# A change to a kernel

A Trainium2 kernel in Tile. Each change is traced through the code before it is run; then its result is given, and at the end why.

## The inputs

From the reference program:

~~~python
D_MODEL = 1024
BATCH = 1
SEQ = 1024
DEPTH = 1
GRID_W = 64
CTX_LEN = 256
MLSTM_HEADS = 4
MLSTM_DH = 128
MLSTM_W = MLSTM_HEADS * MLSTM_DH
MLSTM_CHUNK = 64
QK_CONV = 3
N_GATES = 4 * MLSTM_HEADS
ATTN_HEADS = 8
KV_HEADS = 2
ATTN_DH = 64
ATTN_W = ATTN_HEADS * ATTN_DH
KV_W = KV_HEADS * ATTN_DH
GQA_GROUP = ATTN_HEADS // KV_HEADS
WINDOW = 128
ATTN_BLOCK = 128
ROPE_BASE = 10000.0
ROPE_AXIS_PAIRS = ATTN_DH // 4
MIX_W = MLSTM_W + ATTN_W
IN_SPLITS = (2 * MLSTM_W, 3 * MLSTM_W, 4 * MLSTM_W, 4 * MLSTM_W + N_GATES,
             4 * MLSTM_W + N_GATES + ATTN_W, 4 * MLSTM_W + N_GATES + ATTN_W + KV_W)
IN_COLS = 4 * MLSTM_W + N_GATES + ATTN_W + 2 * KV_W
D_FF = 2816
FFN_CONV = 3
EPS = 1e-6
kernel_name = 'hymba_mlstm_swa_convglu_dit'
_drawn_inputs = setup_inputs
def setup_inputs(seed: int = 0) -> dict:
    key = jax.random.key(seed)
    ks = jax.random.split(key, 20)
    nrm = lambda k, shape, s: jax.random.normal(k, shape, jnp.float32) * s
    f_bias = jnp.linspace(3.0, 6.0, MLSTM_HEADS, dtype=jnp.float32)
    zero_h = jnp.zeros((MLSTM_HEADS,), jnp.float32)
    gate_base = jnp.stack([zero_h, f_bias, zero_h, f_bias]).reshape(-1)
    return {
        'x': nrm(ks[0], (BATCH, SEQ, D_MODEL), 1.0),
        'c': nrm(ks[1], (BATCH, D_MODEL), 1.0),
        'ctx': nrm(ks[2], (BATCH, CTX_LEN, D_MODEL), 1.0),
        'c_ctx': nrm(ks[3], (D_MODEL,), 1.0),
        'w_ada': nrm(ks[4], (DEPTH, D_MODEL, 6 * D_MODEL), 0.5 * D_MODEL ** -0.5),
        'b_ada': nrm(ks[5], (DEPTH, 6 * D_MODEL), 0.02),
        'norm_mix': 1.0 + nrm(ks[6], (DEPTH, D_MODEL), 0.02),
        'norm_ffn': 1.0 + nrm(ks[7], (DEPTH, D_MODEL), 0.02),
        'w_in': nrm(ks[8], (DEPTH, D_MODEL, IN_COLS), D_MODEL ** -0.5),
        'gate_b': gate_base[None, :] + nrm(ks[9], (DEPTH, N_GATES), 0.1),
        'qk_conv_w': nrm(ks[10], (DEPTH, QK_CONV, 2 * MLSTM_W), QK_CONV ** -0.5),
        'qk_conv_b': nrm(ks[11], (DEPTH, 2 * MLSTM_W), 0.02),
        'mlstm_norm': 1.0 + nrm(ks[12], (DEPTH, MLSTM_W), 0.02),
        'attn_sink': nrm(ks[13], (DEPTH, ATTN_HEADS), 0.5),
        'w_out': nrm(ks[14], (DEPTH, MIX_W, D_MODEL), MIX_W ** -0.5),
        'w_up': nrm(ks[15], (DEPTH, D_MODEL, 2 * D_FF), D_MODEL ** -0.5),
        'ffn_conv_w': nrm(ks[16], (DEPTH, FFN_CONV, D_FF), FFN_CONV ** -0.5),
        'ffn_conv_b': nrm(ks[17], (DEPTH, D_FF), 0.02),
        'w_down': nrm(ks[18], (DEPTH, D_FF, D_MODEL), D_FF ** -0.5),
        'final_norm': 1.0 + nrm(ks[19], (D_MODEL,), 0.02),
    }
def setup_inputs(seed=0):
    import zlib
    import numpy as np
    out = dict(_drawn_inputs(seed))
    spreads = {}
    factors = {'ctx': 3.172,
     'norm_mix': 8.0,
     'norm_ffn': 8.0,
     'qk_conv_b': 173.944,
     'mlstm_norm': 32.398,
     'attn_sink': 8.0,
     'ffn_conv_b': 23.414,
     'final_norm': 22.655}
    for name, (base, spread) in spreads.items():
        noise = np.random.default_rng([zlib.crc32(name.encode()), seed]).standard_normal(out[name].shape)
        drawn = base * np.exp(spread * noise) if base else spread * noise
        out[name] = jnp.asarray(drawn.astype(out[name].dtype))
    for name, factor in factors.items():
        out[name] = (out[name] * factor).astype(out[name].dtype)
    return out
~~~

## The kernel

This version passes the check below. Parts that the changes do not touch are left out, as marked.

~~~python
import collections
from contextlib import ExitStack
import numpy as np
import concourse.bass as bass
import concourse.tile as tile
from concourse import mybir
F32 = mybir.dt.float32
F32R = mybir.dt.float32r
BF16 = mybir.dt.bfloat16
AF = mybir.ActivationFunctionType
ALU = mybir.AluOpType
AX = mybir.AxisListType
PSUM = bass.MemoryType.PSUM
DRAM = bass.MemoryType.DRAM
P = 128
D = 1024
KT = D // P
SEQ = 1024
CTX = 256
NL = SEQ // P
NC = CTX // P
NCH = NL + NC
# ... lines 23 to 28 left out
NF = FF // P
# ... lines 30 to 32 left out
XW = 272
PB = 6
# ... lines 35 to 50 left out
MV = ((1, 3), (1, 3), (1, 3))
DB = 2
RB1 = 1
RB = 4
# ... lines 55 to 69 left out
def build(tc, I, out, dbg=None):
    nc = tc.nc
    dbg = dbg or {}
    V, S, G, T = nc.vector, nc.scalar, nc.gpsimd, nc.tensor
    top = ExitStack()
# ... lines 75 to 95 left out
    kvp = top.enter_context(tc.tile_pool(name="kvp", bufs=1, space=DRAM))
# ... lines 97 to 100 left out
    x2_d = [kvp.tile([P, D], F32, name=f"x2_d{b}") for b in range(NL)]
# ... lines 102 to 107 left out
    hps = [rstk.enter_context(tc.tile_pool(name="hp0", bufs=1, side="right")),
           p1.enter_context(tc.tile_pool(name="hp1", bufs=1))]
    hl_ = lambda n: [hps[n].tile([P, KT, 512], F32R, name=f"hl{n}{i}", tag=f"hl{n}{i}") for i in range(2)]
    hl = [hl_(0)]
    cstk = ExitStack()
    sr = cstk.enter_context(tc.tile_pool(name="sr", bufs=2, side="right"))
# ... lines 114 to 120 left out
    st = p1.enter_context(tc.tile_pool(name="st", bufs=2))
    def load_split(src, w, rawf=None, split=True, alloc=True, now=range(2)):
        room = lambda: [st.tile([P, KT, XW], F32R, name=n, tag=n)[:].rearrange("p a b -> p (a b)")[:, :KT * w]
                        .rearrange("p (k f) -> p k f", k=KT) for n in ("wh", "wl")]
        hi, lo = room() if alloc else (None, None)
        raws = {}
        def load(q):
            raws[q] = rawf() if rawf else sr.tile([P, 4, XW], F32, name="wr", tag="wr")
            nc.sync.dma_start(raws[q][:, :, :w], src[:, 4 * q:4 * q + 4, :])
        def cut(q):
            ks, raw = slice(4 * q, 4 * q + 4), raws[q]
# ... lines 132 to 140 left out
        def rest(qs=range(2)):
            nonlocal hi, lo
            if hi is None:
                hi, lo = room()
            for q in qs:
                cut(q)
            return hi, lo
        rest.load = load
# ... lines 149 to 151 left out
    pk = pkk.enter_context(tc.tile_pool(name="pk", bufs=1, space=PSUM))
    pl = plk.enter_context(tc.tile_pool(name="pl", bufs=4, space=PSUM))
# ... lines 154 to 172 left out
    V.tensor_scalar(out=spc("qkc", 0, 32), in0=spc("qkc", 0, 32), scalar1=0.5, scalar2=None, op0=ALU.mult)
# ... lines 174 to 176 left out
    V.tensor_reduce(out=sel[:], in_=ident[:].rearrange("p (g v) -> p v g", g=4)[:, 0:2], axis=AX.X, op=ALU.add)
    S.activation(spc("c4", 0, 4 * KT), spc("c4", 0, 4 * KT), AF.Silu)
    V.tensor_reduce(out=spc("c", 0, 4), in_=ident[:].rearrange("p (q v) -> p q v", q=4), axis=AX.X, op=ALU.add)
    xis, pts = {}, {}
    def x_load(c):
        xis[c] = xin.tile([P, D], F32, name="xi", tag="xi")
        src = I["ctx"][c * P:(c + 1) * P, :] if c < NC else I["x"][(c - NC) * P:(c - NC + 1) * P, :]
# ... lines 184 to 189 left out
        V.tensor_scalar(out=xi[:], in0=xi[:], scalar1=rstd[:, c:c + 1], scalar2=None, op0=ALU.mult)
    def x_trans(c, qs=range(2)):
        xi = xis[c]
        for q in qs:
            pts[c, q] = pl.tile([P, 4, P], F32, name="pt", tag="l")
# ... lines 195 to 204 left out
    def ada_load(n, q, cut=1):
        if n == 3:
            wt = st.tile([P, KT, XW], F32R, name="wt", tag=("wh", "wl")[q])
# ... lines 208 to 218 left out
    def ada_mm(n, q):
        if q == 0:
            if n in (0, 1):
                pas[-1] = pk.tile([P, SEQ], F32, name="pa", tag="pp")
            pas[n] = pas[-1][:, 512 * (n // 2):512 * (n // 2) + 512]
        pa, wa = pas[n], wps.pop((n, q))
# ... lines 225 to 235 left out
        V.tensor_tensor(out=dst[:, k4], in0=pm[:, 0:8].rearrange("p (j c) -> p j c", j=4),
                        in1=bc(spc(("bsh_a", "bsc_a")[n // 2], 4 * half, 4), 2), op=ALU.add)
# ... lines 238 to 240 left out
    hn = [0]
    def modulate(half, grp, ks=range(4)):
        t0, w, j, dst = ((0, 256, 1, hc), (256, 512, 0, hl[0]), (768, 512, 0, hl[-1]))[grp]
        hhs = {}
        kts = [4 * half + k for k in ks]
        kts.sort(key=lambda kt: kt % 4 not in MV[grp])
        for kt in kts:
            hhs[kt] = ym[:, 3 + hn[0] % HB, :w]
            hn[0] += 1
            eng = V if kt % 4 in MV[grp] else G
            eng.tensor_scalar(out=hhs[kt], in0=xT[:, kt, t0:t0 + w], scalar1=modG[:, kt, j:j + 1],
                              scalar2=modS[:, kt, j:j + 1], op0=ALU.mult, op1=ALU.add)
        for kt in kts:
# ... lines 254 to 258 left out
        T.matmul(ps, st_hi, mv_hi, start=first, stop=False)
        T.matmul(ps, st_hi, mv_lo, start=False, stop=False)
        T.matmul(ps, st_lo, mv_hi, start=False, stop=last)
# ... lines 262 to 268 left out
        V.tensor_tensor(out=sv(dst), in0=sv(dst), in1=sv(ta[:])[:, :, ::-1], op=ALU.add)
# ... lines 270 to 277 left out
        for kt in kts:
# ... lines 279 to 281 left out
        V.tensor_tensor(out=gates[:, c, :], in0=px[:, 0:16], in1=rwc("gate_b"), op=ALU.add)
# ... lines 283 to 293 left out
        for _ in range(n):
# ... lines 295 to 383 left out
        V.tensor_scalar(out=rwc("gain"), in0=rwc("gain"), scalar1=0.5, scalar2=None, op0=ALU.mult)
# ... lines 385 to 409 left out
    order = (list(range(NCH)), [1, 0] + list(range(NCH - 1, NC - 1, -1)))
# ... lines 411 to 416 left out
        V.scalar_tensor_tensor(out=fl(e_), in0=fl(z), scalar=-1.0, in1=fl(z), op0=ALU.mult, op1=ALU.min)
        S.activation(fl(e_), fl(e_), AF.Exp)
        V.tensor_scalar(out=fl(u_), in0=fl(e_), scalar1=2.0, scalar2=None, op0=ALU.add)
        V.reciprocal(fl(u_), fl(u_))
        V.tensor_tensor(out=fl(e_), in0=fl(e_), in1=fl(u_), op=ALU.mult)
        V.tensor_tensor(out=fl(u_), in0=fl(e_), in1=fl(e_), op=ALU.mult)
        V.tensor_scalar(out=fl(pz), in0=fl(u_), scalar1=1.0 / 15, scalar2=None, op0=ALU.mult)
        for k in (13, 11, 9, 7, 5, 3):
            V.scalar_tensor_tensor(out=fl(pz), in0=fl(pz), scalar=1.0 / k, in1=fl(u_), op0=ALU.add, op1=ALU.mult)
        V.scalar_tensor_tensor(out=fl(pz), in0=fl(pz), scalar=1.0, in1=fl(e_), op0=ALU.add, op1=ALU.mult)
        V.tensor_scalar(out=fl(z), in0=fl(z), scalar1=0.0, scalar2=None, op0=ALU.min)
        V.scalar_tensor_tensor(out=fl(lf), in0=fl(pz), scalar=-2.0, in1=fl(z), op0=ALU.mult, op1=ALU.add)
# ... lines 429 to 435 left out
        V.tensor_tensor(out=fl(a_), in0=fl(li), in1=fl(cum), op=ALU.subtract)
# ... lines 437 to 443 left out
        V.tensor_scalar(out=dg[:, 0], in0=ident[:40, :40], scalar1=cm[:, 0, P - 1:P], scalar2=None, op0=ALU.mult)
        V.tensor_scalar(out=dg[:, 1], in0=ident[:40, :40], scalar1=cm[:, 1, 0:1], scalar2=None, op0=ALU.mult)
# ... lines 446 to 458 left out
        V.tensor_tensor(out=fl(M_), in0=fl(m0), in1=fl(cmx), op=ALU.max)
        V.tensor_tensor(out=fl(gi), in0=fl(m0), in1=fl(M_), op=ALU.subtract)
        S.activation(fl(gi), fl(gi), AF.Exp)
        V.scalar_tensor_tensor(out=fl(gfl), in0=fl(cum), scalar=-1.0, in1=fl(M_), op0=ALU.mult, op1=ALU.subtract)
        V.tensor_scalar(out=fl(gfl), in0=fl(gfl), scalar1=88.0, scalar2=None, op0=ALU.min)
        S.activation(fl(gfl), fl(gfl), AF.Exp)
        V.tensor_tensor(out=fl(gw), in0=fl(a_), in1=fl(me), op=ALU.subtract)
        S.activation(fl(gw), fl(gw), AF.Exp)
        V.tensor_scalar(out=fl(gw), in0=fl(gw), scalar1=float(DH) ** -0.5, scalar2=None, op0=ALU.mult)
        V.tensor_tensor(out=fl(gd), in0=fl(m0), in1=fl(me), op=ALU.subtract)
# ... lines 469 to 491 left out
    def dense(h, wkq, wvo, kT, qT, va):
# ... lines 493 to 498 left out
        def kq(which):
            pp = pk.tile([P, SEQ], F32, name="pp", tag="pp")
# ... lines 501 to 503 left out
            parts = ((0, 0), (1, 0), (0, 1))
# ... lines 505 to 532 left out
        for kt in range(KT):
# ... lines 534 to 558 left out
    def mlstm(h, kT, qT, va):
# ... lines 560 to 590 left out
        prev = None
        for i, c in enumerate(order[1][:-1]):
# ... lines 593 to 609 left out
            prev = nx
# ... lines 611 to 633 left out
        def first(c):
# ... lines 635 to 641 left out
        def second(c):
# ... lines 643 to 658 left out
            def rest():
                S.activation(hid[:, b], nm[:, 0, 0:DH], AF.Copy, scale=dn[:, 0:1])
                V.scalar_tensor_tensor(out=hid[:, b], in0=nm[:, 1, 0:DH], scalar=dn[:, 1:2], in1=hid[:, b],
                                       op0=ALU.mult, op1=ALU.add)
                yield
                S.activation(nm[:, 0, 0:DH], hid[:, b], AF.Square, accum_out=hss[:, b:b + 1])
                yield
# ... lines 666 to 690 left out
        for _ in tail:
# ... lines 692 to 708 left out
    def ada_second():
# ... lines 710 to 726 left out
        prev = None
        for i, (n, r) in enumerate(pieces):
            w2 = tiles.pop(i)
# ... lines 730 to 736 left out
            if r == 3 and n:
                total(n - 1, prev)
            prev = acc if r == R4 - 1 else prev
# ... lines 740 to 742 left out
        total(1, prev)
    def row(i):
        return row_d[8 * i:8 * i + 8, :].rearrange("(o a) b -> o (a b)", o=1).broadcast_to([P, D])
    def kprep(c):
# ... lines 747 to 754 left out
        hi, lo = (kT2[i][:, :, c * P:(c + 1) * P] for i in range(2))
        S.copy(hi, pv)
        V.tensor_tensor(out=lo, in0=pv, in1=hi.bitcast(F32), op=ALU.subtract)
    def qproj(i, b):
        px = pd.tile([P, 512], F32, name="px", tag="d")
        for kt in range(KT):
# ... lines 761 to 764 left out
        if i == 0:
            zs.append(pq.tile([P, 2, 2 * P], F32, name="z", tag="p_", bufs=PB, padded_shape=[P, 2, 321]))
        rotate(zs[b][:, i], px[:, :256], 4, b)
    def qtrans(i, b):
# ... lines 769 to 771 left out
        V.scalar_tensor_tensor(out=qs[:, :, 1], in0=qh, scalar=float(ADH) ** -0.5, in1=qs[:, :, 0].bitcast(F32),
                               op0=ALU.mult, op1=ALU.subtract)
# ... lines 774 to 778 left out
        S.copy(QT[:], pt[:].rearrange("p (j q) -> p j q", j=4))
        nc.sync.dma_start(q_d[b][:, 4 * i:4 * i + 4, :], QT[:].bitcast(F32))
    def load_wo(kt, room, eng, halves=False):
        raw = wm.tile([P, D], F32, name="wor", tag="wor", bufs=2)
        dma = nc.sync.dma_start(raw[:], I["w_out"][kt * P:(kt + 1) * P, :])
        yield
        hi, lo = room()
        wos.append((hi, lo))
        for cs in (slice(0, 512), slice(512, D)) if halves else (slice(0, D),):
            eng.tensor_tensor(out=raw[:, cs], in0=raw[:, cs], in1=rga[:, cs], op=ALU.mult)
            yield
            S.copy(hi[:, cs], raw[:, cs])
            yield
            V.tensor_tensor(out=lo[:, cs], in0=raw[:, cs], in1=hi[:, cs].bitcast(F32), op=ALU.subtract)
            yield
    def wo_room(kt):
        if kt == 0:
            return [wm.tile([P, D], F32R, name=f"wo{n}0")[:] for n in "hl"]
        if kt % 2:
            wrm.append(hps[0].tile([P, KT, 512], F32R, name="wrm", tag=f"hl0{kt // 2}")[:].rearrange("p a b -> p (a b)"))
        o = 2 * D * ((kt - 1) % 2)
        return wrm[-1][:, o:o + D], wrm[-1][:, o + D:o + 2 * D]
    def load_vv(k):
        raw = wm.tile([P, D], F32, name="wor", tag="wor", bufs=2)
        rv = raw[:, 0:5 * P].rearrange("p (c e) -> p c e", c=5)
# ... lines 804 to 806 left out
        S.copy(vh, rv)
        V.tensor_tensor(out=vl, in0=rv, in1=vh.bitcast(F32), op=ALU.subtract)
# ... lines 809 to 814 left out
    def push(g):
        next(g)
        qpend.append(g)
        if len(qpend) > LAG:
            next(qpend.pop(0), 0)
    qseq = [(i, b) for h_ in range(2) for i in range(2) for b in range(4 * h_, 4 * h_ + 4)]
    def qgen():
        for t, (i, b) in enumerate(qseq):
# ... lines 823 to 825 left out
            for _ in range(-(-len(kgens) // max(2 * NL - 1 - t, 1))):
                push(kgens.pop(0))
            if loads:
                loads.pop(0)()
            for k in wosteps.pop(0) if wosteps else ():
                if k >= len(wog):
                    wog.append(load_wo(k, lambda k=k: wo_room(k), V))
                next(wog[k], None)
            if t == 2 * NL - 2:
                load_q(0)
    ada = ada_second()
    ahead_load = lambda h, i: load_split(I["w_h"][h, i] if h < H else I["w_q"][i], 256, split=False, alloc=False)
# ... lines 838 to 844 left out
    for w in dense(0, wkq, [wvo], *cur):
        if w == 0:
            if n in GC:
                next(chain, 0)
            if n == NL:
# ... lines 850 to 853 left out
    for _ in chain:
        pass
    dump("lf", fl(lf)); dump("cum", fl(cum)); dump("M", fl(M_)); dump("m0", fl(m0))
    for h in range(H):
# ... lines 858 to 860 left out
        else:
            wq = [wkq]
            late = lambda: wq.append(load_split(I["w_q"][1], 256, lambda: pq.tile([P, 4, 256], F32, name="wr", tag="rga")))
            for _ in ada:
# ... lines 865 to 873 left out
            pq = rstk.enter_context(tc.tile_pool(name="pq", bufs=1, side="right"))
# ... lines 875 to 877 left out
        with tc.manual_schedule(engines=order_):
            dn = dense(h + 1, wkq, wvo, *nh) if nh else qgen()
            rate = RATE if nh else RATE3
            for n, _ in enumerate(mlstm(h, *cur)):
                if nh is None and n == LW3:
                    late()
                    rga = pq.tile([P, D], F32, name="rga", tag="rga")
                    nc.sync.dma_start(rga[:], row(0))
                if nh and n in (2, LW):
                    w = wnext((n // LW,))
                    if n == LW:
                        wvo.append(w)
# ... lines 890 to 897 left out
                while debt > 0:
                    w = next(dn, None)
                    if w is None:
                        break
                    debt -= w
            if nh is None:
                mstk.close()
                plk.close()
                pl = pT = pa_.enter_context(tc.tile_pool(name="pT", bufs=2, space=PSUM))
                pO = pa_.enter_context(tc.tile_pool(name="pO", bufs=1, space=PSUM))
                pU = pa_.enter_context(tc.tile_pool(name="pU", bufs=1, space=PSUM))
                wm = rstk.enter_context(tc.tile_pool(name="wm", bufs=1, side="right"))
# ... lines 910 to 913 left out
                loads += [lambda: load_vv(0), lambda: load_vv(1)]
                wosteps += WOS
            for _ in dn:
                pass
        cur = nh
    dump("ym", ym[:].rearrange("p b e -> p (b e)"))
    dump("ada2", ada2[:])
    push(qtrans(*qseq[-1]))
    p1.close()
    p2 = ExitStack()
    yp = p2.enter_context(tc.tile_pool(name="yp", bufs=1))
    yTa = yp.tile([P, 4, SEQ], F32, name="yTa")
# ... lines 926 to 931 stand in the diff
    x2t = lambda: lw.tile([P, D], F32, name="x2", tag="x2", bufs=2)
    t2 = pa_.enter_context(tc.tile_pool(name="t2", bufs=2))
    class Wout:
        def __init__(self, b, attn):
            self.b, self.attn, self.k0, self.po = b, attn, 4 * attn, None
        def tr(self):
            self.po = pO.tile([P, 512], F32, name="po", tag="o")
            for j in range(4):
                T.transpose(self.po[:, j * P:(j + 1) * P], ym[:, self.b, j * P:(j + 1) * P], ident[:])
        def load(self):
            b = self.b
            self.xb = t3.tile([P, D], F32, name="x2", tag="x2") if self.attn else x2t()
            if self.attn:
                xs[b] = self.xb[:]
            nc.sync.dma_start(self.xb[:], x2_d[b][:] if self.attn else I["x"][b * P:(b + 1) * P, :])
        def hi(self):
            self.h, self.l = (t2.tile([P, 512], F32R, name=n, tag=n, bufs=1) for n in ("ymh", "yml"))
            r = lambda a: a[:].rearrange("p (j q) -> p j q", j=4)
            self.src = yTa[:, :, self.b * P:self.b * P + P] if self.attn else r(self.po)
            S.copy(r(self.h), self.src)
        def lo(self):
            r = lambda a: a[:].rearrange("p (j q) -> p j q", j=4)
            V.tensor_tensor(out=r(self.l), in0=self.src, in1=r(self.h).bitcast(F32), op=ALU.subtract)
        def mm(self, n, kt):
            if kt == 0:
                self.po = pO.tile([P, 512], F32, name="po", tag="o")
            ns, js = slice(512 * n, 512 * n + 512), slice(kt * P, kt * P + P)
            w = wos[self.k0 + kt]
            mm3(self.po[:], self.h[:, js], self.l[:, js], w[0][:, ns], w[1][:, ns], kt == 0, kt == 3)
        def add(self, n):
            ns = slice(512 * n, 512 * n + 512)
            V.tensor_tensor(out=self.xb[:, ns], in0=self.po[:], in1=self.xb[:, ns], op=ALU.add)
            if n == 1:
                nc.sync.dma_start(x2_d[self.b][:], self.xb[:])
    class Pair:
        def __init__(self, b, g, r):
            self.b, self.g, self.r = b, g, r
            self.lb, self.hb = max(b - 1, 0), min(b + 1, NL - 1)
# ... lines 970 to 975 left out
        def sk(self, j):
            self.sps[j] = pSs[j][0].tile([P, 1024], F32, name="sps", tag=pSs[j][1])
            e = 512 + self.nb * P
            S.copy(self.sps[j][:, e:e + 1], sink[:, self.h0 + j:self.h0 + j + 1])
        def S(self, j):
# ... lines 981 to 985 left out
            bs = slice(CTX + self.lb * P, CTX + (self.hb + 1) * P)
# ... lines 987 to 990 left out
            if b > 0:
                T.matmul(band[:, 0:P], identb[:], amask[:, 0], start=False, stop=b == NL - 1)
            if b < NL - 1:
# ... lines 994 to 997 left out
        def ex(self, j):
            self.p[j] = pq.tile([P, 642], F32, name="p_", tag="p_", bufs=PB)
            S.activation(self.p[j][:, :self.nk + 1], self.sv[j], AF.Exp, bias=self.nm[:, j:j + 1], scale=1.0,
                         accum_out=self.ss[:, j:j + 1])
        def nrm(self):
            V.reciprocal(self.ss[:], self.ss[:])
            for j in range(2):
                w = slice(0, self.nk)
                G.tensor_scalar(out=self.p[j][:, w], in0=self.p[j][:, w], scalar1=self.ss[:, j:j + 1],
# ... lines 1007 to 1009 left out
        def tr(self, i):
# ... lines 1011 to 1013 left out
            for kk, kb in enumerate(self.kr(i)):
# ... lines 1015 to 1017 left out
        def hi(self, i):
            w = len(self.kr(i)) * 2 * P
            if w:
                self.ph[i] = pq.tile([P, 512], F32R, name="ph", tag="qs", bufs=3)
                S.copy(self.ph[i][:, :w], self.pt[i][:, :w])
        def lo(self, i):
            w = len(self.kr(i)) * 2 * P
            if w:
                self.pl[i] = pq.tile([P, 512], F32R, name="pl_", tag="QTo", bufs=3)
                V.tensor_tensor(out=self.pl[i][:, :w], in0=self.pt[i][:, :w], in1=self.ph[i][:, :w].bitcast(F32),
                                op=ALU.subtract)
        def pv(self, i):
            if i == 0:
                self.u = pU.tile([P, 2 * P], F32, name="u", tag="u")
            last = self.nkb - 1
            for m, part in enumerate((self.ph, self.pl)):
                for kk, kb in enumerate(self.kr(i)):
                    c = kb if kb < NC else self.lb + kb
                    T.matmul(self.u[:], vv[:, c, self.g], part[i][:, kk * 2 * P:(kk + 1) * 2 * P],
                             start=kb + m == 0, stop=kb == last and m == 1)
        def y1(self):
            self.ut = t2.tile([P, P], F32, name="ut", tag="ut", bufs=2)
            S.copy(self.ut[0:64], self.u[64:128, 0:P])
            S.copy(self.ut[64:128], self.u[0:64, P:2 * P])
        def y2(self):
            u, ut = self.u, self.ut
# ... lines 1044 to 1049 stand in the diff
    live = {}
    wogs = []
    def rows_step():
        for q in list(wogs):
            if next(q, 0) == 0:
                wogs.remove(q)
    more = collections.defaultdict(list)
    def token(w, t):
        more[t, 1] += [w.load, w.tr]
        more[t, 2] += [w.hi]
        more[t + 1, 3] += [w.lo]
        tail_of(w, t)
    def tail_of(w, t):
        m = lambda n, k: lambda: w.mm(n, k)
        more[t + 1, 1] += [m(0, 0)]
        more[t + 1, 2] += [m(0, 1)]
        more[t + 2, 0] += [m(0, 2)]
        more[t + 2, 1] += [m(0, 3), lambda: w.add(0)]
        more[t + 3, 0] += [m(1, 0)]
        more[t + 3, 1] += [m(1, 1)]
        more[t + 3, 2] += [m(1, 2), m(1, 3), lambda: w.add(1)]
    def fill(t, i):
        for f_ in more.pop((t, i), ()):
            f_()
    w0, f0 = Wout(0, 0), Wout(0, 1)
    more[0, 0] = [lambda k=k: w0.mm(0, k) for k in range(4)] + [lambda: w0.add(0)]
    more[0, 2] = [lambda k=k: w0.mm(1, k) for k in range(2)]
    more[1, 0] = [lambda: w0.mm(1, 2)]
    more[1, 1] = [lambda: w0.mm(1, 3), lambda: w0.add(1)]
    for b in range(1, NL):
        token(Wout(b, 0), 4 * b - 2)
    n = len(pairs)
# ... lines 1082 to 1087 stand in the diff
    live[0] = Pair(*pairs[0])
# ... lines 1089 to 1096 stand in the diff
            room = [wop.tile([P, D], F32R, name=f"wo{n}{k}")[:] for n in "hl"]
            with tc.issue_after(lq):
                wogs.append(load_wo(k, lambda room=room: room, G, True))
                next(wogs[-1])
        if t + 1 < len(pairs):
            live[t + 1] = Pair(*pairs[t + 1])
        N, A, B, C, E = (live.get(t + 1 - i, null) for i in range(5))
        A.S(0)
        E.lo(2)
        B.nrm()
        fill(t, 3)
        rows_step()
        if t == 0:
            next(qpend.pop(0), 0)
            w0.tr()
            pdk.close()
            pSs.append((pa_.enter_context(tc.tile_pool(name="pS", bufs=1, space=PSUM, side="right")), "s"))
            live[0].sk(1)
            w0.hi()
            live[0].S(1)
            w0.lo()
# ... lines 1118 to 1121 left out
        C.hi(0)
# ... lines 1123 to 1125 left out
        C.lo(0)
# ... lines 1127 to 1134 left out
        C.hi(1)
# ... lines 1136 to 1138 left out
        C.lo(1)
        A.ex(1)
        N.sk(1)
        C.hi(2)
        fill(t, 2)
        C.pv(0)
        live.pop(t - 3, None)
    E = live[n - 1]
    E.lo(2)
    E.pv(1)
    E.pv(2)
    E.y1()
    E.y2()
    for k in sorted(more):
        fill(*k)
    assert not wogs
    attn.__exit__(None, None, None)
    pa_.close()
    lastk.close()
# ... lines 1158 to 1164 stand in the diff
    tbk = ExitStack()
    tbp = tbk.enter_context(tc.tile_pool(name="tbp", bufs=1, side="right", reuse_waits="tile"))
    B11, B21, B22, T1, T2, T3, T4 = range(7)
    def split2(hi, lo, src):
        S.copy(hi, src)
# ... lines 1170 to 1175 stand in the diff
    pu = ExitStack()
    pA = pu.enter_context(tc.tile_pool(name="pA", bufs=2, space=PSUM, reuse_waits="tile"))
    pTk = ExitStack()
# ... lines 1179 to 1212 stand in the diff
            V.tensor_scalar(out=hns[b][:, 512:D], in0=xs[b][:, 512:D], scalar1=rs[b][:, 0:1], scalar2=None, op0=ALU.mult)
# ... lines 1214 to 1220 stand in the diff
            pts.setdefault(b, [None] * 4)
            for i in sorted({kt // 2 for kt in kts}):
                pts[b][i] = pT.tile([P, 4, P], F32, name="pt", tag="t")
        for kt in kts or range(KT):
            T.transpose(pts[b][kt // w][:, kt % w], hns[b][:, kt * P:(kt + 1) * P], ident[:])
# ... lines 1226 to 1234 stand in the diff
            if kt // w % 2 == 0:
# ... lines 1236 to 1347 stand in the diff
    add = lambda e, o, x, y: e.tensor_tensor(out=o, in0=x, in1=y, op=ALU.add)
    def load_R(m, ts=(0, 1), R=None):
        R = R or [fr.tile([P, 2 + 3 * t, 512], F32, name=f"R{'ab'[t]}", tag=f"R{t}") if t in ts else None for t in range(2)]
        for t in ts:
            R[t] = R[t] or fr.tile([P, 2 + 3 * t, 512], F32, name=f"R{'ab'[t]}", tag=f"R{t}")
            nc.sync.dma_start(R[t][:, 0:2], I["w_up"][m, :, 2 * t:2 * t + 2].rearrange("p q k f -> p q (k f)"))
        return R
    def sums_v(R, e=V):
        add(e, R[1][:, 2], R[1][:, 1], R[1][:, 0])
        sub(e, R[1][:, 3], R[1][:, 2], R[0][:, 0])
# ... lines 1358 to 1406 stand in the diff
    sp_order.__enter__()
    blocks = [m for j in range(KD) for m in (j, j + KD)]
    R = load_R(blocks[1])
    tbk.close()
    fsk = ExitStack()
    fs = fsk.enter_context(tc.tile_pool(name="fs", bufs=2, side="right", reuse_waits="tile"))
    h1, h2_ = slice(0, 512), slice(512, 1024)
    class Block:
        def __init__(self, i, W, before):
            self.i, self.m, self.W, self.before = i, blocks[i], W, before
            self.w = lambda k: spc("ffc", 4 * self.m + k)
        def rooms(self):
            self.u2 = fs.tile([P, 512], F32, name="u2", tag="u2")
            self.u3 = fs.tile([P, 512], F32, name="u3", tag="u3", bufs=1)
            self.av = fs.tile([P, SEQ], F32, name="av", tag="av", bufs=1)
        def pe(self, n):
            if n in "abced":
                setattr(self, n, newp(n))
            ps, wt, j, blk = {"a": (0, 0, B11), "b": (1, 1, T2), "A": (0, 1, B21), "c": (1, 0, T1), "e": (2, 1, T3),
                              "d": (2, 0, T4), "C": (3, 0, B22)}[n], None, None, None
            wt, j, blk = ps
            prod(getattr(self, n.lower()), self.W[wt], j, blk, n not in "AC", True)
        def sn_(self):
            self.sn = fs.tile([P, 512], F32, name="sn", tag="sn")
            S.copy(self.sn[:], self.a[:])
# ... lines 1432 to 1456 left out
        def mul2(self):
            G.tensor_tensor(out=self.tt[:, h2_], in0=self.vt[:], in1=self.tt[:, h2_], op=ALU.mult)
        def combine(self):
            tt, put = self.tt, lambda n, src: nc.sync.dma_start(act_d[n, self.m % KD][:], src)
            put(("a11", "a12")[self.m >= KD], tt[:, h1])
            if self.m < KD:
                s3 = fs.tile([P, 512], F32, name="s3", tag="s3", bufs=1)
                sub(G, s3[:], tt[:, h1], tt[:, h2_])
# ... lines 1465 to 1468 left out
            add(G, p[:, h2_], p[:, h2_], tt[:, h2_])
            put("s1", p[:, h2_])
            sub(G, p[:, h1], p[:, h2_], p[:, h1])
            put("s2", p[:, h1])
            sub(G, tt[:, h1], tt[:, h1], p[:, h1])
# ... lines 1474 to 1479 left out
    B.a, B.c, B.d, B.e, B.u2c = ar0, ps0["c"], ps0["d"], ps0["e"], u2b
    W = {0: wsplit(R, 0)}
    C = Block(1, W, B)
    C.pe("a")
    add(V, B.u2[:], ps0["b"][:], ar0[:])
    sums_v(R)
    add(V, ar0[:], ps_a2[:], ar0[:])
    add(V, u2b[:], ps0["f"][:], B.u2[:])
    W[1] = wsplit(R, 1)
    C.sn_()
    sums_g(R)
    B.av2()
    W[2] = wsplit(R, 2)
    B.av1()
    B.ident_()
    W[3] = wsplit(R, 3)
    R = load_R(blocks[2])
    for i in range(1, NF):
        last = i == NF - 1
# ... lines 1499 to 1503 left out
        def split_w(*ns):
            for n in ns:
                if not last:
                    W[n] = wsplit(R, n)
        if i == 1:
# ... lines 1509 to 1518 left out
            sums_v(R)
# ... lines 1520 to 1524 left out
            sums_g(R)
            B.combine()
            split_w(2, 3)
            R = load_R(blocks[3], (1,), Rn)
# ... lines 1529 to 1538 left out
        if i > 2:
            if not last:
                sums_v(R)
# ... lines 1542 to 1544 left out
        if i == NF - 2:
            nc.sync.dma_start(er[:], I["w_down"][0:2 * P, 0:512].rearrange("(k p) f -> p k f", p=P))
            nc.sync.dma_start(ar0[:], act_d["a11", 0][:])
        B.combine()
        if last:
            split2(e0[0][:], e0[1][:], er[:])
            split2(a0[0][:], a0[1][:], ar0[:])
# ... lines 1552 to 1554 left out
        if i == 2:
            sums_v(R)
            split_w(0)
        if last:
            C.pe("C")
            break
        sums_g(R)
# ... lines 1562 to 1567 left out
        R = Rn and load_R(blocks[i + 2], (1,), Rn)
# ... lines 1569 to 1572 left out
    gb = g.enter_context(tc.tile_pool(name="gb", bufs=1, reuse_waits="tile"))
    gw = g.enter_context(tc.tile_pool(name="gw", bufs=DB, reuse_waits="tile"))
# ... lines 1575 to 1577 left out
    b11 = [er] + [pair(gb, f"b11_{k}") for k in range(1, 4)]
# ... lines 1579 to 1584 left out
    raws, ops = {}, {}
# ... lines 1586 to 1589 left out
    def apair(dst, n, kts):
        for x, kt in enumerate(kts):
            nc.sync.dma_start(dst[:, x], act_d[n, kt][:])
    def halves2(srcs, n, tag, g):
        pool = gw if (g - 1) % 3 < 2 else gt
        t = [pool.tile([P, 2, 512], F32R, name=tag + x, tag=tag + x, bufs=None if pool is gw else 1) for x in "hl"]
        x = 0
        for src in srcs:
            w = src.shape[1]
            split2(t[0][:, x:x + w], t[1][:, x:x + w], src)
# ... lines 1600 to 1606 left out
    for a, kt in ((a6, 6), (a7, 7)):
        nc.sync.dma_start(a[:], act_d["a11", kt][:])
    w0 = [[e[:, k] for e in e0] for k in range(2)]
    split2(a1h[:], a1l[:], a1[:])
    ops[0] = w0, [[a[:] for a in a0], [a1h[:], a1l[:]]]
    C.av1()
    def cut(n):
        j = n % NP
        m = len(PAIRS[j])
        W_, A_ = raws.pop(n)
        if n == len(steps) - 1:
            wt, at = ([e0[y][:, x] for x in range(2)] for y in range(2))
            split2(*wt, W_[:, 0])
            split2(*at, A_[:, 0])
            ops[n] = [wt], [at]
            return
        wt, at = halves2([W_[:, 0:m]], m, "d", n), halves2(A_ if type(A_) is list else [A_[:, 0:m]], m, "a", n)
        ops[n] = [[t[:, x] for t in wt] for x in range(m)], [[t[:, x] for t in at] for x in range(m)]
# ... lines 1625 to 1637 left out
    pD = g.enter_context(tc.tile_pool(name="pD", bufs=1, space=PSUM, reuse_waits="tile"))
    gt = g.enter_context(tc.tile_pool(name="gt", bufs=1, reuse_waits="tile"))
    go = g.enter_context(tc.tile_pool(name="go", bufs=1, reuse_waits="tile"))
# ... lines 1641 to 1653 left out
    raw = lambda: pair(gt, "br", tag="br", bufs=RB)
    more = {}
    def load(n):
# ... lines 1657 to 1659 left out
        W_ = {"m1": b11, "m6": b11, "m7": b22, "m4": b11}[p][j] if p in ("m1", "m6", "m7", "m4") else raw()
        blk = {"m1": (0, 0), "m2": (1, 0), "m3": (1, 1), "m5": (0, 1)}.get(p)
# ... lines 1662 to 1666 left out
        A_ = pair(gt, "ar", tag="ar", bufs=3)
        apair(A_, left[p], PAIRS[j])
        raws[n] = W_, A_
# ... lines 1670 to 1680 left out
        V.scalar_tensor_tensor(out=o[:, 512:D], in0=o[:, 512:D], scalar=r, in1=fnr[:, 512:D], op0=ALU.mult, op1=ALU.mult)
# ... lines 1682 to 1688 left out
        V.scalar_tensor_tensor(out=o[:], in0=o[:], scalar=r, in1=fnr[:], op0=ALU.mult, op1=ALU.mult)
# ... lines 1690 to 1705 left out
        V.tensor_tensor(out=t[:], in0=Y[i][:], in1=gfr[:, 0:512], op=ALU.mult)
# ... lines 1707 to 1710 left out
        S.activation(r, r, AF.Sqrt, bias=eps_t[:], scale=1.0 / D)
# ... lines 1712 to 1715 left out
    after = {"m1": lambda i: S.copy(us[i][:], X[i][:]), "m6": lambda i: add(V, us[i][:], Y[i][:], us[i][:]),
             "m2": after_m2, "m7": after_m7, "m5": after_m5, "m4": after_m4}
    products = [("m1", X, True), ("m6", Y, True), ("m2", X, False), ("m7", Y, True), ("m5", X, True), ("m4", Y, True),
                ("m3", X, False)]
    def dprod(ps, w, ac, i, first, last, fresh):
        js = slice(i * P, i * P + P)
        for n, (sa, sw) in enumerate(((0, 0), (0, 1), (1, 0))):
            T.matmul(ps[:], ac[sa][:, js], w[sw], start=first and n == 0, stop=last and n == 2,
                     skip_group_check=not fresh)
# ... lines 1725 to 1727 left out
    for t, (p, ps, fresh) in enumerate(products):
        for j in range(NP):
# ... lines 1730 to 1745 left out
            if n + 2 in raws:
                q, k = steps[n + 2]
                m = len(PAIRS[k])
                W_ = raws[n + 2][0]
                if q == "m5":
                    W_ = W_[:, 0:m]
# ... lines 1752 to 1775 left out
        if p == "m4":
            part = lambda f_, *bs: [lambda b=b: f_(b) for b in bs]
# ... lines 1778 to 1793 left out
def host_pack(inp):
    f = lambda n: np.asarray(inp[n])
    cols = lambda a: np.ascontiguousarray(a.reshape(-1, P).T)
# ... lines 1797 to 1875 left out
~~~

## The check

Each version is built for the chip and then run in the instruction-level simulator with its race detector on. The run must end, and the outputs must be finite and agree with the reference within bounds. A version can fail by a data race, a semaphore race, a deadlock, NaN or inf, wrong values, a read of memory that it has not written, or a refusal by the build. The simulator fills memory that was never written with NaN and refuses most reads of bytes that still belong to an earlier tile. Tile gives a tile its slot at its first write; tiles of one tag take their slots in the order in which the code first writes them, while other ready work may be reordered; a deadlock over slots is found when the kernel is built.

## Change 1, to the kernel above

~~~diff
--- before.py
+++ after.py
@@ -926,6 +926,7 @@
     wop = p2.enter_context(tc.tile_pool(name="wop", bufs=1))
     pb_ = ExitStack()
     t3 = pb_.enter_context(tc.tile_pool(name="t3", bufs=2, reuse_waits="tile"))
+    t4 = pb_.enter_context(tc.tile_pool(name="t4", bufs=2, reuse_waits="tile"))
     xs = {}
     lastk = ExitStack()
     lw = lastk.enter_context(tc.tile_pool(name="lw", bufs=1))
@@ -1044,6 +1045,15 @@
             yf = yTa[:, 2 * self.g + self.r, self.b * P:(self.b + 1) * P]
             V.tensor_tensor(out=yf[0:64], in0=u[0:64, 0:P], in1=ut[0:64], op=ALU.add)
             V.tensor_tensor(out=yf[64:128], in0=u[64:128, P:2 * P], in1=ut[64:128], op=ALU.add)
+    order = [4, 1, 5, 2, 6, 3, 7]
+    ys = {}
+    yslice = lambda b: yTa[:, :, b * P:(b + 1) * P]
+    sub = lambda e, o, x, y: e.tensor_tensor(out=o, in0=x, in1=y, op=ALU.subtract)
+    def ysplit_h(b, eng=G):
+        ys[b] = [t4.tile([P, 4, P], F32R, name=f"y{n}", tag=f"y{n}", bufs=3 if n == "h" else 2) for n in "hl"]
+        eng.copy(ys[b][0][:], yslice(b)) if eng is S else eng.tensor_copy(ys[b][0][:], yslice(b))
+    def ysplit_l(b):
+        sub(V, ys[b][1][:], yslice(b), ys[b][0][:].bitcast(F32))
     pairs = [(b, g, r) for b in range(NL) for g in range(KVH) for r in range(2)]
     pSs = [(pk, "pp")]
     null = type("N", (), {"__getattr__": lambda s, n: (lambda *a: None)})()
@@ -1082,6 +1092,11 @@
     more[n - 4, 0] += [f0.load]
     more[n - 3, 2] += [f0.hi, f0.lo]
     tail_of(f0, n - 2)
+    more[n - 5, 0] += [lambda: ysplit_h(order[0], S)]
+    more[n - 5, 2] += [lambda: ysplit_l(order[0])]
+    more[n - 4, 0] += [lambda: ysplit_h(order[1], S)]
+    more[n - 3, 0] += [lambda: ysplit_l(order[1])]
+    more[n - 2, 0] += [lambda: ysplit_h(order[2], S)]
     attn = tc.manual_schedule(engines={mybir.EngineType.PE, mybir.EngineType.DVE, mybir.EngineType.Activation,
                                        mybir.EngineType.Pool})
     attn.__enter__()
@@ -1089,8 +1104,8 @@
     live[0].sk(0)
     w0.load()
     for t in range(n + 2):
-        blk, sub = divmod(t, 4)
-        if sub == 0 and blk + 1 < NL:
+        blk, nth = divmod(t, 4)
+        if nth == 0 and blk + 1 < NL:
             lq = load_q(blk + 1)
         if t in WOT:
             k = 4 + WOT.index(t)
@@ -1158,7 +1173,7 @@
     pkk.close()
     rstk.close()
     rst2 = ExitStack()
-    t4 = pb_.enter_context(tc.tile_pool(name="t4", bufs=2, reuse_waits="tile"))
+    t5 = pb_.enter_context(tc.tile_pool(name="t5", bufs=2, reuse_waits="tile"))
     eW = top.enter_context(tc.tile_pool(name="eW", bufs=1, side="right", reuse_waits="tile"))
     hbp = rst2.enter_context(tc.tile_pool(name="hbp", bufs=1, side="right", reuse_waits="tile"))
     hB = [hbp.tile([P, 7, 4, 512], F32R, name=f"hB{i}") for i in range(2)]
@@ -1170,6 +1185,8 @@
         V.tensor_tensor(out=lo, in0=src, in1=hi.bitcast(F32), op=ALU.subtract)
     er = eW.tile([P, 2, 512], F32, name="er")
     e0 = [eW.tile([P, 2, 512], F32R, name=f"e0{n}") for n in "hl"]
+    ar0 = eW.tile([P, 512], F32, name="ar0")
+    a0 = [eW.tile([P, 512], F32R, name=f"a0{n}") for n in "hl"]
     nc.sync.dma_start(er[:], I["w_up"][0, :, 0:2].rearrange("p q k f -> p q (k f)"))
     split2(e0[0][:], e0[1][:], er[:])
     flat = lambda a: a[:].rearrange("p a b -> p (a b)")
@@ -1179,34 +1196,32 @@
     pT = pTk.enter_context(tc.tile_pool(name="pT2", bufs=4, space=PSUM, side="right", reuse_waits="tile"))
     pOk = ExitStack()
     pO = pOk.enter_context(tc.tile_pool(name="pO2", bufs=2, space=PSUM, reuse_waits="tile"))
-    ys, hns, rs, pts, raws, tbs = ({} for _ in range(6))
-    sub = lambda e, o, x, y: e.tensor_tensor(out=o, in0=x, in1=y, op=ALU.subtract)
-    yslice = lambda b: yTa[:, :, b * P:(b + 1) * P]
-    def ysplit_h(b, eng=G):
-        ys[b] = [t4.tile([P, 4, P], F32R, name=f"y{n}", tag=f"y{n}", bufs=3 if n == "h" else 2) for n in "hl"]
-        eng.copy(ys[b][0][:], yslice(b)) if eng is S else eng.tensor_copy(ys[b][0][:], yslice(b))
-    def ysplit_l(b):
-        sub(V, ys[b][1][:], yslice(b), ys[b][0][:].bitcast(F32))
+    hns, rs, pts, raws, tbs = ({} for _ in range(5))
+    last = order[-1]
     def load_x(b):
         xs[b] = t3.tile([P, D], F32, name="x2", tag="x2")[:]
         nc.sync.dma_start(xs[b], x2_d[b][:])
-    def wout_n(b, n):
+    def wout_n(b, n, mid=None):
         ns = slice(512 * n, 512 * n + 512)
         po = pO.tile([P, 512], F32, name="po", tag="o")
         yh, yl = ys[b]
         for kt in range(4):
+            if kt == 2 and mid:
+                mid()
             mm3(po[:], yh[:, kt], yl[:, kt], wos[4 + kt][0][:, ns], wos[4 + kt][1][:, ns], kt == 0, kt == 3)
         return lambda: V.tensor_tensor(out=xs[b][:, ns], in0=po[:], in1=xs[b][:, ns], op=ALU.add)
     def sq(b, n):
         if n == 0:
-            hns[b] = t4.tile([P, D], F32, name="hn", tag="hn")
-            rs[b] = t4.tile([P, 3], F32, name="r2", tag="r2")
+            hns[b] = t5.tile([P, D], F32, name="hn", tag="hn")
+            rs[b] = t5.tile([P, 3], F32, name="r2", tag="r2")
         ns = slice(512 * n, 512 * n + 512)
         S.activation(hns[b][:, ns], xs[b][:, ns], AF.Square, accum_out=rs[b][:, n:n + 1])
         if n == 1:
+            run(1)
             V.tensor_scalar(out=rs[b][:, 2:3], in0=rs[b][:, 0:1], scalar1=1.0 / D, scalar2=EPS, op0=ALU.mult, op1=ALU.add)
             S.activation(rs[b][:, 0:1], rs[b][:, 1:2], AF.Sqrt, bias=rs[b][:, 2:3], scale=1.0 / D)
     def norm_b(b, halves=False):
+        run(1)
         V.reciprocal(rs[b][:, 0:1], rs[b][:, 0:1])
         if halves:
             S.activation(hns[b][:, 0:512], xs[b][:, 0:512], AF.Copy, scale=rs[b][:, 0:1])
@@ -1214,7 +1229,7 @@
         else:
             S.activation(hns[b][:], xs[b], AF.Copy, scale=rs[b][:, 0:1])
     def trans(b, kts=None):
-        w = 2 if b == 4 else 4
+        w = 2 if b == last else 4
         if not kts:
             pts[b] = [pT.tile([P, 4, P], F32, name="pt", tag="t") for _ in range(KT // w)]
         else:
@@ -1226,9 +1241,8 @@
     def evac(b, kts=None):
         w = KT // len(pts[b])
         if b not in raws:
-            raws[b] = (tbp.tile([P, 2, 4, P], F32, name="raw00") if b == 0 else
-                       er[:].rearrange("p a (k t) -> p a k t", k=4) if b == 4 else
-                       tbp.tile([P, 2, 4, P], F32, name="raw", tag=f"raw{b // 4}", bufs=RB1 if b > 4 else 2))
+            raws[b] = (er[:].rearrange("p a (k t) -> p a k t", k=4) if b == last else
+                       tbp.tile([P, 2, 4, P], F32, name="raw", tag=f"raw{b // 4}", bufs=1 if b >= 4 else 2))
         for kt in kts or range(KT):
             ga, sh = ada2[:, 16 + kt:17 + kt], ada2[:, 8 + kt:9 + kt]
             o, i_ = raws[b][:, kt // 4, kt % 4], pts[b][kt // w][:, kt % w]
@@ -1236,112 +1250,105 @@
                 S.activation(o, i_, AF.Identity, bias=sh, scale=ga)
             else:
                 V.tensor_scalar(out=o, in0=i_, scalar1=ga, scalar2=sh, op0=ALU.mult, op1=ALU.add)
-    def split(eng, b, blk, w, src, defer=False):
+    held = []
+    def run(n=99):
+        for _ in range(min(n, len(held))):
+            held.pop(0)()
+    def split(b, blk, w, src, hi_eng=S):
         ts = slice(b % 4 * P, b % 4 * P + P)
         hi, lo = (hB[i][:, blk:blk + w, :, ts] for i in range(2))
-        (V.tensor_copy if defer else S.copy)(hi, src)
-        rest = lambda: sub(eng, lo, src, hi.bitcast(F32))
-        return rest if defer else rest()
+        (S.copy if hi_eng is S else hi_eng.tensor_copy)(hi, src)
+        return lambda: sub(V, lo, src, hi.bitcast(F32))
     def sum1(b):
         sub(V, raws[b - 4][:, 0], raws[b][:, 0], raws[b - 4][:, 0])
     def sum2(b):
-        tbs[b] = tbp.tile([P, 1, 4, P], F32, name="tb", tag="tb", bufs=2)
+        tbs[b] = tbp.tile([P, 1, 4, P], F32, name="tb", tag="tb", bufs=1)
         sub(V, tbs[b][:, 0], raws[b][:, 1], raws[b - 4][:, 0])
     def sum3(b, e=V):
         sub(e, raws[b][:, 0], raws[b][:, 1], raws[b][:, 0])
     def sum4(b, e=V):
         sub(e, raws[b - 4][:, 1], raws[b - 4][:, 1], tbs[b][:, 0])
-    def sum34(b):
-        sum3(b)
-        sum4(b)
-    split_t1 = lambda b: split(V, b, T1, 1, raws[b - 4][:, 0:1])
-    split_t2 = lambda b: split(V, b, T2, 1, tbs[b][:])
-    def split34(b):
-        parts = [(raws[b][:, 0:1], T3), (raws[b - 4][:, 1:2], T4)]
-        ts = slice(b % 4 * P, b % 4 * P + P)
-        for src, blk in parts:
-            S.copy(hB[0][:, blk:blk + 1, :, ts], src)
-        def lo():
-            for src, blk in parts:
-                sub(V, hB[1][:, blk:blk + 1, :, ts], src, hB[0][:, blk:blk + 1, :, ts].bitcast(F32))
-        return lo
-    def prod(ps, wt, j, blk, first, last, by_part=False):
-        parts = ((0, 0), (0, 1), (1, 0))
-        for kt, (sw, part) in ([(kt, p_) for p_ in parts for kt in range(4)] if by_part else
-                               [(kt, p_) for kt in range(4) for p_ in parts]):
-            T.matmul(ps[:], wt[sw][:, j, kt * P:kt * P + P], hB[part][:, blk, kt, :],
-                     start=first and kt == 0 and sw + part == 0, stop=last and kt == 3 and sw == 1,
-                     skip_group_check=not first)
-    load_x(1)
-    order = [1, 5, 2, 6, 3, 7, 4]
+    split_b = lambda b: split(b, B22, 1, raws[b][:, 1:2])
+    split_t1 = lambda b: split(b, T1, 1, raws[b - 4][:, 0:1])
+    split_t2 = lambda b: split(b, T2, 1, tbs[b][:])
+    split_t3 = lambda b: split(b, T3, 1, raws[b][:, 0:1])
+    split_t4 = lambda b: split(b, T4, 1, raws[b - 4][:, 1:2])
+    parts = ((0, 0), (0, 1), (1, 0))
+    def prod(ps, wt, j, blk, first, last, by_part=None, cols=slice(0, 512), kts=range(4)):
+        seq = [(kt, p_) for p_ in by_part for kt in kts] if by_part else [(kt, p_) for kt in kts for p_ in parts]
+        for n, (kt, (sw, part)) in enumerate(seq):
+            T.matmul(ps[:, cols], wt[sw][:, j, kt * P:kt * P + P], hB[part][:, blk, kt, cols],
+                     start=first and n == 0, stop=last and n == len(seq) - 1, skip_group_check=not first)
+    load_x(order[0])
     fence = tc.manual_schedule(engines={mybir.EngineType.PE, mybir.EngineType.DVE, mybir.EngineType.Activation,
                                         mybir.EngineType.Pool})
     fence.__enter__()
-    ysplit_h(1, S)
-    ysplit_h(5)
-    ysplit_l(1)
     sq(0, 0)
     sq(0, 1)
     norm_b(0)
-    load_x(5)
+    load_x(order[1])
     late = None
-    last = order[-1]
     for i, b in enumerate(order):
         prev = order[i - 1] if i else None
         pp = order[i - 2] if i > 1 else 0 if i == 1 else None
         add0 = wout_n(b, 0)
         if prev is not None:
             sq(prev, 1)
+            norm_b(prev)
+        run()
         if pp is not None:
             evac(pp)
-        if prev is not None:
-            norm_b(prev)
-        if i + 2 < len(order):
+        if 0 < i and i + 2 < len(order):
             ysplit_h(order[i + 2])
-        if i + 1 < len(order):
+        if 0 < i and i + 1 < len(order):
             ysplit_l(order[i + 1])
-        lo = split(V if b == last else G, pp, B11, 2, raws[pp][:], True) if pp is not None and pp < 4 else None
+        if pp is not None and pp >= 4:
+            held.append(split_b(pp))
         add0()
         sq(b, 0)
-        if lo:
-            lo()
-        if late and b != last:
-            late()()
+        if pp is not None and pp < 4:
+            held.append(split(pp, B11, 2, raws[pp][:], V))
+            if late is not None:
+                held.append(split_t3(late))
+                held.append(split_t4(late))
             late = None
+            run(1)
         if pp is not None and pp >= 4:
             sum1(pp)
             sum2(pp)
-            split(V, pp, B22, 1, raws[pp][:, 1:2])
-            split_t1(pp)
-            late = lambda a=pp: split34(a)
-        add1 = wout_n(b, 1)
-        trans(prev if i else 0)
-        add1()
-        if pp is not None and pp >= 4:
-            split_t2(pp)
-            sum34(pp)
+            held.append(split_t1(pp))
+            held.append(split_t2(pp))
+            run(2)
+            held += [lambda a=pp: sum3(a), lambda a=pp: sum4(a)]
+            late = pp
         if b != last:
+            add1 = wout_n(b, 1)
+            trans(prev if i else 0)
+            add1()
             nc.sync.dma_start(x2_d[b][:], xs[b])
         if i + 2 < len(order):
             load_x(order[i + 2])
-    ps_a = pA.tile([P, 512], F32, name="pa", tag="a")
-    prod(ps_a, e0, 0, B11, True, True)
-    late()()
-    sq(4, 1)
-    norm_b(4, True)
-    nc.scalar.dma_start(x2_d[4][:], xs[4])
-    evac(7)
-    trans(4, (4, 5, 6, 7))
-    ps_a2 = pA.tile([P, 512], F32, name="pa2", tag="a")
-    prod(ps_a2, e0, 1, B21, True, True)
-    trans(4, (0, 1, 2, 3))
+    ps_a, ps_a2 = (pA.tile([P, 512], F32, name="pa", tag="a") for _ in range(2))
+    c3, c1 = slice(0, 384), slice(384, 512)
+    add1 = wout_n(last, 1, lambda: trans(prev))
+    evac(prev)
+    add1()
+    lo3 = split(prev, B11, 2, raws[prev][:])
+    sq(last, 1)
+    norm_b(last, True)
+    prod(ps_a, e0, 0, B11, True, True, None, c3)
+    prod(ps_a2, e0, 1, B21, True, False, None, c3, range(2))
+    trans(last, (4, 5, 6, 7))
+    prod(ps_a2, e0, 1, B21, False, True, None, c3, range(2, 4))
+    trans(last, (0, 1, 2, 3))
+    prod(ps_a, e0, 0, B11, True, True, None, c1)
+    prod(ps_a2, e0, 1, B21, True, True, None, c1)
+    lo3()
+    nc.scalar.dma_start(x2_d[last][:], xs[last])
     pOk.close()
     pB = pu.enter_context(tc.tile_pool(name="pB", bufs=2, space=PSUM, reuse_waits="tile"))
     pb_.close()
     p2.close()
-    a0p = top.enter_context(tc.tile_pool(name="a0p", bufs=1, reuse_waits="tile"))
-    ar0 = a0p.tile([P, 512], F32, name="ar0")
-    a0 = [a0p.tile([P, 512], F32R, name=f"a0{n}") for n in "hl"]
     f = ExitStack()
     fr = f.enter_context(tc.tile_pool(name="fr", bufs=1, reuse_waits="tile"))
     fw = f.enter_context(tc.tile_pool(name="fw", bufs=5, reuse_waits="tile"))
@@ -1358,49 +1365,55 @@
     def sums_g(R, e=V):
         sub(e, R[1][:, 4], R[0][:, 1], R[1][:, 3])
         sub(e, R[1][:, 1], R[0][:, 0], R[1][:, 1])
-    def wsplit(R, n, eng=V):
+    def wsplit(R, n):
+        return wsplit_h(R, n)()
+    def wsplit_h(R, n):
         src = (R[0][:], R[1][:, 2:4], R[1][:, 0:2], R[1][:, 4:5])[n]
         w = src.shape[1]
         wt = [fw.tile([P, w, 512], F32R, name=f"w{n}{w}", tag=f"w{n}{w}", bufs=5 if w == 2 else 2) for n in "hl"]
         S.copy(wt[0][:], src)
-        sub(eng, wt[1][:], src, wt[0][:].bitcast(F32))
-        return wt
+        def lo():
+            sub(V, wt[1][:], src, wt[0][:].bitcast(F32))
+            return wt
+        return lo
     R = load_R(0)
     sums_v(R)
-    evac(4, range(4, 8))
+    evac(last, range(4, 8))
     sub(V, R[1][:, 4], R[0][:, 1], R[1][:, 3])
-    sub(G, R[1][:, 1], R[0][:, 0], R[1][:, 1])
-    split(V, 7, B22, 1, raws[7][:, 1:2])
-    split(V, 4, B22, 1, raws[4][:, 1:2])
-    wB = wsplit(R, 3)
-    sum1(7)
-    evac(4, range(4))
-    sum1(4)
-    wS = wsplit(R, 1)
-    split_t1(7)
-    split_t1(4)
+    lo_b = split_b(last)
+    wB = wsplit_h(R, 3)
+    evac(last, range(4))
+    lo_b()
+    wB = wB()
+    sum1(last)
+    wS = wsplit_h(R, 1)
+    lo_1 = split_t1(last)
     S.copy(ar0[:], ps_a[:])
-    sum2(7)
-    sum2(4)
-    split_t2(7)
-    split_t2(4)
+    run()
+    wS = wS()
+    sum2(last)
+    lo_1()
+    sub(V, R[1][:, 1], R[0][:, 0], R[1][:, 1])
+    lo_2 = split_t2(last)
+    lo_2()
+    lo_3, lo_4 = split_t3(late), split_t4(late)
+    wA = wsplit_h(R, 2)
+    lo_3()
+    sum3(last)
+    wA = wA()
+    lo_5 = split_t3(last)
+    lo_5()
+    lo_4()
+    sum4(last)
+    split_t4(last)()
     pTk.close()
     pC = pu.enter_context(tc.tile_pool(name="pC", bufs=4, space=PSUM, side="right", reuse_waits="tile"))
     newp = lambda n: (pA if n == "a" else pB if n in "fb" else pC).tile([P, 512], F32, name="p" + n,
                                                                     tag={"a": "a", "f": "b", "b": "b"}.get(n, "c"))
     ps0 = {n: newp(n) for n in "fcbed"}
-    prod(ps0["f"], wB, 0, B22, True, True, True)
-    prod(ps0["c"], wS, 0, T1, True, True)
+    prod(ps0["f"], wB, 0, B22, True, True, parts)
+    prod(ps0["c"], wS, 0, T1, True, True, ((0, 0), (1, 0), (0, 1)))
     prod(ps0["b"], wS, 1, T2, True, True)
-    wA = wsplit(R, 2)
-    sum3(7)
-    sum3(4)
-    split(V, 7, T3, 1, raws[7][:, 0:1])
-    split(V, 4, T3, 1, raws[4][:, 0:1])
-    sum4(7)
-    sum4(4)
-    split(V, 7, T4, 1, raws[3][:, 1:2])
-    split(V, 4, T4, 1, raws[0][:, 1:2])
     prod(ps0["e"], wA, 1, T3, True, True)
     prod(ps0["d"], wA, 0, T4, True, True)
     sp_order = tc.manual_schedule(engines={mybir.EngineType.SP})
~~~

### Trace

1. Hunks in order.
 - New pool `t4` (bufs=2) in `pb_`, opened before `lw`.
 - `order`, `ys`, `yslice`, `sub`, `ysplit_h`, `ysplit_l` now defined before attention; `order` becomes `[4, 1, 5, 2, 6, 3, 7]`. Tags `yh` (3 slots) and `yl` (2 slots), 2 KiB each.
 - Five closures added to `more` at t = n-5 to n-2; loop variable `sub` renamed `nth`.
 - `hn` and `r2` move to the new pool `t5`; `ar0`, `a0` move into `eW`.
 - `wout_n` gets `mid`; `sq` and `norm_b` call `run(1)`; `evac` sends only `last` to `er`; tags `raw0` (2), `raw1` (1).
 - `split` returns its low half as a closure; `held` and `run` added; `tb` drops to one slot; `prod` gets `cols` and `kts`.
 - Main loop over `order` rewritten; the tail with `ps_a`, `ps_a2` is cut into columns `c3` (0:384) and `c1` (384:512).
 - `wsplit` is divided; the sequence after `load_R(0)` is reordered; `a0p` is removed.

2. Attention closures. n = 32. `ysplit_h(order[0], S)` runs at t=27 and reads yTa for b=4, whose pairs are 16 to 19. `E` is `live.get(t - 3)`, so those pairs reach their last stage about t=22. Block 1 at t=28 is older still. Block 5 (pairs 20 to 23) is done about t=26 and is read at t=30. All three sources are written first. `sub` is called inside `ysplit_l` during the loop, and `blk, nth = divmod(t, 4)` keeps it a function. The left-out loop lines might name `sub`; that cannot be judged.

3. Slots of `yh`: first writes are 4, 1, 5, then 2 at i=1, 6 at i=2, 3 at i=3, 7 at i=4. The fourth takes the slot of b=4, whose `wout_n(4, 1)` was written at i=0; the fifth takes b=1's slot, last read at i=1. For `yl`: 4, 1, then 5 at i=1 over b=4, and 2 at i=2 over b=1. Each low half exists before its `wout_n`: 5 is made at i=1 and used at i=2. Nothing is overwritten early.

4. `t3` tag `x2`: f0 (xs[0]), 4, then 1 over xs[0] after `norm_b(0)`, then `load_x(5)` at the end of i=0 over xs[4]. Could that load land before `sq(4, 1)` and `norm_b(4)` at i=1? A tile's release depends on all its accessors, the later ones included, and SP is not among the fence's engines, so the load waits without blocking a listed engine.

5. `held`, first trips. i=0: nothing is held. i=1 (b=1, pp=0): `evac(0)`, then `split(0, B11, 2, ..., V)` and `run(1)` finish its low half. i=2 (b=5, pp=4): `split_b(4)` is held; `sum1(4)` overwrites raws[0][:, 0], whose split is already complete; t1 and t2 are appended, and `run(2)` finishes B22 and T1. Left: [t2 low, sum3(4), sum4(4)].

6. Middle trip, i=3 (b=2, pp=1): `sq(5, 1)` runs t2 low, `norm_b(5)` runs sum3, `run()` runs sum4, which reads tbs[4]. Then `evac(1)`, split(1), T3(4) and T4(4) high halves; `run(1)` finishes block 1. i=4: T3 and T4 low halves run in `sq(2, 1)` and `norm_b(2)`, before `evac(5)` takes the single `raw1` slot from raws[4]. `sum2(5)` takes `tb` after sum4(4). Would `evac(2)` at i=5 steal raws[0]? Its last reader, T4(4) low, was run at i=4, so no.

7. Last trip, i=6 (b=7, prev=3, pp=6): T3(5) and T4(5) finish, `evac(6)`, B22, sum1, sum2, T1. Left: [t2 low(6), sum3(6), sum4(6)], `late`=6. `if b != last` skips `add1`, `trans` and the store. Up to here B11 and B21 of `hB` have been filled, high and low, for b=0, 1, 2: ts = 0:128, 128:256, 256:384.

8. Tail. `evac(prev)` fills raws[3], and `lo3 = split(prev, B11, 2, raws[prev][:])` writes `hB[0]` for blocks B11 and B21, ts = 3·128 to 512. The write of `hB[1]` there is only inside the returned lambda `sub(V, lo, src, hi.bitcast(F32))`. `held` never receives it, so neither `run(1)` in `sq(last, 1)` nor the one in `norm_b` reaches it; they run t2 low(6) and sum3(6).

9. Products over `c3`: `prod(ps_a, e0, 0, B11, True, True, None, c3)` reads columns 0:384 of both parts, all written per step 7. `ps_a2` begins at kt 0 and 1 and goes on at kt 2 and 3 with `first` False and `skip_group_check`; the transposes between go to `pT` tiles in other banks, so its bits survive. As to its reads and its bits, this part is sound.

10. Products over `c1`: do they need the low half? `prod(ps_a, e0, 0, B11, True, True, None, c1)` has `by_part` None, so it walks `parts = ((0, 0), (0, 1), (1, 0))` for each kt. The second entry has sw=0, part=1, so the moving operand is `hB[1][:, 0, kt, 384:512]`. `prod(ps_a2, ..., c1)` does likewise with `hB[1][:, 1, kt, 384:512]`. The call `lo3()` stands on the line after both.

11. Does any other line write `hB[1]` at blocks 0 and 1, columns 384:512? Only b%4 == 3 reaches these columns: b=3 with B11 (w=2) and b=7, whose splits go to B22 and T1 to T4, and come later. `hB[1]` is a fresh tile from `hbp` and those bytes have no earlier writer. Tile derives dependencies from code order, so the matmul has no writer to wait for; the later `lo3` waits for the matmul instead. So no reordering rescues it either. The matmul reads bytes that are unwritten or left by the pools closed by `rstk.close()`.

12. Starting `c1` with `start=True` in the bank holding `c3`: per the Trainium skill's PSUM page, `first_mm` clears the bank's has_written bits and not data. The matmuls of both `c3` groups all come before it, so their sums are not cleared.

13. After `load_R(0)`: `run()` executes sum4(6) before `sum2(last)` reuses `tb`; `sum1(last)` changes raws[3][:, 0] after `lo3`. `split_t3(late)` reads raws[6][:, 0] after sum3(6), and `split_t4(late)` reads raws[2][:, 1] after sum4(6). `wS = wS()` and `wA = wA()` come before the products. `R[1][:, 1]` is made before `wsplit_h(R, 2)`. `a0` and `ar0` move from the left to the right stack, about 6 KiB; the full total cannot be formed.

14. Weighing: the read of `hB[1]` columns 384:512 ahead of `lo3()` happens on every schedule. The simulator either refuses it as another tile's bytes or meets never-written memory; both are that same class, ahead of any NaN in an output. Space on the left side in attention is another unsettled risk. The forecast is a read of unwritten memory at the `c1` products.

Verdict before the run: it reads memory that it has not written, or goes out of bounds (chance of passing: 4 in 100).

### Result

The version read memory that it had not written, or went out of bounds.

~~~text
RuntimeError: Attempt to read data for sbuf tensor hB1_7475 (id: 841) accessed memory that's potentially conflicting with
  - p__6858 (line 1000, 
~~~

## Why change 1 failed

Another version passed the same check. Against the failing version:

~~~diff
--- before.py
+++ after.py
@@ -1278,7 +1278,8 @@
         seq = [(kt, p_) for p_ in by_part for kt in kts] if by_part else [(kt, p_) for kt in kts for p_ in parts]
         for n, (kt, (sw, part)) in enumerate(seq):
             T.matmul(ps[:, cols], wt[sw][:, j, kt * P:kt * P + P], hB[part][:, blk, kt, cols],
-                     start=first and n == 0, stop=last and n == len(seq) - 1, skip_group_check=not first)
+                     start=first and n == 0, stop=last and n == len(seq) - 1,
+                     skip_group_check=not first and len(kts) == 4)
     load_x(order[0])
     fence = tc.manual_schedule(engines={mybir.EngineType.PE, mybir.EngineType.DVE, mybir.EngineType.Activation,
                                         mybir.EngineType.Pool})
@@ -1336,6 +1337,7 @@
     lo3 = split(prev, B11, 2, raws[prev][:])
     sq(last, 1)
     norm_b(last, True)
+    lo3()
     prod(ps_a, e0, 0, B11, True, True, None, c3)
     prod(ps_a2, e0, 1, B21, True, False, None, c3, range(2))
     trans(last, (4, 5, 6, 7))
@@ -1343,7 +1345,6 @@
     trans(last, (0, 1, 2, 3))
     prod(ps_a, e0, 0, B11, True, True, None, c1)
     prod(ps_a2, e0, 1, B21, True, True, None, c1)
-    lo3()
     nc.scalar.dma_start(x2_d[last][:], xs[last])
     pOk.close()
     pB = pu.enter_context(tc.tile_pool(name="pB", bufs=2, space=PSUM, reuse_waits="tile"))
~~~

`lo3 = split(prev, B11, 2, raws[prev][:])` with `prev` = 3 writes only the high half, in `hB[0]`. The low half, `hB[1]` for B11 and B21 in columns 384:512, is written only when the returned `lambda: sub(V, lo, src, hi.bitcast(F32))` is called. Both `c1` products stand before `lo3()`, and `parts` contains (0, 1), so `prod(ps_a, e0, 0, B11, True, True, None, c1)` reads `hB[1]` there. That product is likely the first offender; the message names no reading instruction. No earlier line writes those bytes. They still belong to an attention tile `p_` from `pq`, a pool in `rstk`, which was closed before `hbp` opened. The message reports `hB1` as potentially conflicting with `p__6858`.

Dependencies follow code order, so the product has no writer to wait for. The rule comes from the code order and the message.

The repair puts `lo3()` ahead of all five product calls and removes the late one. This cures the fault, since the writer now precedes the reader. The `skip_group_check` change cannot write those bytes.

A chip would be harmed: nothing there replaces the missing write, so stale attention data would enter `ps_a` and `ps_a2` as the low part (not run).

The trace in hindsight. The forecast was right, and by the real cause. Step 10 decided it, with step 8 showing that `held` never receives the low half and step 11 that no other line fills columns 384:512. The result settles the pair left open in step 11: the bytes were not merely unwritten but still belonged to `p_`. The build reached a program, so the space doubt of step 14 did not stop it.

Steps 9 and 12 remain unsettled as to the simulator's group check: `ps_a2` has the `stop` of its `c3` group under `skip_group_check`, and the passing version drops that flag for the second of the two `c3` calls. Whether the old flag would also fail is not run. Step 2 rested in part on left-out loop lines.

To carry over. When a helper changes from writing both halves at once to returning a closure for the second, find the call of every closure and check that it stands before the first product that reads that half over those columns.
